# A change to a kernel

A Trainium2 kernel in raw Bass. Each change is traced through the code before it is run; then its result is given, and at the end why.

## The inputs

From the reference program:

~~~python
D_MODEL = 1024
BATCH = 1
SEQ = 256
DEPTH = 1
D_INNER = D_MODEL
M_WIDTH = D_INNER // 2
M_HEADS = 4
M_HEAD_DIM = M_WIDTH // M_HEADS
H_WIDTH = D_INNER - M_WIDTH
H_GROUPS = 8
HYENA_ORDER = 2
N_DIR = 2
CHUNK = 128
FILTER_EMB = 33
FILTER_HIDDEN = 64
N_SIN = 3
DECAY_TARGET = 1e-2
FAST_DECAY_PCT = 0.3
SLOW_DECAY_PCT = 1.5
D_FF = 4 * D_MODEL
N_GATE = 2 * N_DIR * M_HEADS
EPS = 1e-6
OFF_MQ = 0
OFF_MK = OFF_MQ + M_WIDTH
OFF_HV = OFF_MK + M_WIDTH
OFF_HX1 = OFF_HV + H_WIDTH
OFF_HX2 = OFF_HX1 + H_WIDTH
N_CONV = OFF_HX2 + H_WIDTH
OFF_MV = N_CONV
OFF_MO = OFF_MV + M_WIDTH
OFF_GATE = OFF_MO + M_WIDTH
N_IN = OFF_GATE + N_GATE
MIX_WIDTH = D_MODEL
ATTN_WIDTH = MIX_WIDTH // 2
POOL_WIDTH = MIX_WIDTH - ATTN_WIDTH
N_HEADS = 8
HEAD_DIM = ATTN_WIDTH // N_HEADS
DILATED_BRANCHES = ((128, 1), (512, 4), (2048, 16))
MAX_SPAN = 2048
Q_BLOCK = 128
POOL_WINDOWS = (2, 4, 8, 16)
POOL_GROUP = POOL_WIDTH // len(POOL_WINDOWS)
PEER_HEADS = 8
PEER_NKEYS = 128
N_MOD = 6
def setup_inputs(seed=0):
    out = dict(first_inputs(seed))
    for name, value in second_inputs(seed + 1).items():
        if name != "x":
            out[name + "_2"] = value
    return out
def setup_inputs(seed=0):
    import zlib
    import numpy as np
    out = dict(_drawn_inputs(seed))
    spreads = {}
    factors = {'b_ada_2': 7.25, 'norm1_g_2': 7.321, 'pool_scale_2': 5.168, 'norm2_g_2': 4.818}
    for name, (base, spread) in spreads.items():
        noise = np.random.default_rng([zlib.crc32(name.encode()), seed]).standard_normal(out[name].shape)
        drawn = base * np.exp(spread * noise) if base else spread * noise
        out[name] = __import__('jax').numpy.asarray(drawn.astype(out[name].dtype))
    for name, factor in factors.items():
        out[name] = (out[name] * factor).astype(out[name].dtype)
    return out
~~~

## The kernel

This version passes the check below. Parts that the changes do not touch are left out, as marked.

~~~python
import math
from contextlib import ExitStack
import numpy as np
import concourse.bass as bass
import concourse.mybir as mybir
P = 128
T = 256
TT = T // P
D = 1024
DC = D // P
FF = 4 * D
HALF = 512
HC = HALF // P
M_HEADS = 4
FILTER_EMB, FILTER_HIDDEN = 33, 64
A_HEADS, A_DIM = 8, 64
HEAD_ORDER = (0, 2, 4, 6, 1, 3, 5, 7)
BRANCHES = ((128, 1), (512, 4), (2048, 16))
WINDOWS = (2, 4, 8, 16)
PAD = 16
PEER_HEADS, NKEYS, TOPK = 8, 128, 16
SLOTS = PEER_HEADS * TOPK
N_MOD = 6
EPS = 1e-6
NEG = -1e30
LOWEST = -3.0e38
BESIDE = 48
GROUP = 4
RING = 4
TILE = D
F32 = mybir.dt.float32
F32R = mybir.dt.float32r
U32 = mybir.dt.uint32
ALU = mybir.AluOpType
ACT = mybir.ActivationFunctionType
AX = mybir.AxisListType
STREAM = {}
_at = 0
for _name, _n in (("conv", 20), ("ogate", 4), ("value", 4), ("out", 8), ("mlp_in", 32), ("mlp_out", 32),
                  ("qk", 8), ("pool_in", 4), ("value2", 4), ("out2", 8), ("peer_q", 16)):
    STREAM[_name] = _at
    _at += _n
N_TILES = _at
COLS = {}
_at = 0
for _name, _n in (("norm_mix_pre", DC), ("norm_mix_post", DC), ("norm_mlp_pre", DC), ("norm_mlp_post", DC),
                  ("tap0", 20), ("tap1", 20), ("tap2", 20), ("conv_b", 20), ("mlstm_norm", HC),
                  ("hyena_norm", HC), ("norm1", DC), ("pool_scale", HC), ("norm2", DC), ("final", DC),
                  ("b_ada", N_MOD * DC), ("c", DC), ("b_gates", 1), ("filt_b", 3), ("filt_freq", 3)):
    COLS[_name] = _at
    _at += _n
N_COLS = _at
CONST = {}
# ... lines 54 to 57 left out
N_CONST = _at
# ... lines 59 to 66 left out
COUNT_AT = A_HEADS * P + A_HEADS * T
ATT_COLS = COUNT_AT + HC * T
class Queue:
    def __init__(self, engine, sem):
        self.engine, self.sem, self.n, self.i, self.per = engine, sem, 32, None, 0
        engine.sem_inc(sem, self.n)
    def after(self, *steps):
        for sem, value in steps:
            self.engine.wait_ge(sem, value)
    def mark(self, instruction):
        instruction.then_inc(self.sem, 1)
        self.n += 1
        return (self.sem, self.n if self.i is None else self.n + self.i * self.per)
    def enter(self, i, per):
        self.i, self.per, self.first = i, per, self.n
    def again(self, i):
        self.i, self.n = i, self.first
    def leave(self, trips):
        assert self.n == self.first + self.per, (self.n - self.first, self.per)
        self.n = self.first + trips * self.per
        self.i = None
        return (self.sem, self.n)
    def before(self, nth):
        assert self.first + nth > self.per
        return (self.sem, self.i * self.per + (self.first + nth - self.per))
    def last(self):
        return (self.sem, self.n)
    def last_at(self, back=0):
        return (self.sem, self.i * self.per + (self.n + back))
def build(nc, x_d, tiles_d, u_d, v_d, ada_d, cols_d, const_d, const1_d, att_d, gate_w_d, f1_d, f23_d, f4_d,
          fbias_d, poolw_d, keys_d, out_d):
    ctx = ExitStack()
    with ctx:
        def sem(name):
            return ctx.enter_context(nc.semaphore(name))
        def sb(name, shape, stack=ctx, dt=F32):
            return stack.enter_context(nc.sbuf_tensor(name, [P, *shape], dt))
        PE = Queue(nc.tensor, sem("pe_steps"))
        VE = Queue(nc.vector, sem("vector_steps"))
        SE = Queue(nc.scalar, sem("scalar_steps"))
        GP = Queue(nc.gpsimd, sem("gpsimd_steps"))
        banks = [ctx.enter_context(nc.psum_tensor(f"bank{n}", [P, 512], F32)) for n in range(8)]
        freed = {}
        def free(*numbers):
            PE.after(*(freed[b] for b in numbers if b in freed))
        ring = sb("ring", [RING, TILE])
        cols = sb("cols", [N_COLS])
        const = sb("const", [N_CONST])
        xT = sb("xT", [DC, T])
        h_hi, h_lo = sb("h_hi", [DC, T], dt=F32R), sb("h_lo", [DC, T], dt=F32R)
        w_hi, w_lo = sb("w_hi", [2, TILE], dt=F32R), sb("w_lo", [2, TILE], dt=F32R)
        rstd = sb("rstd", [T])
        mod = sb("mod", [N_MOD * DC])
        gain = sb("gain", [DC])
        def col(name, c=0, n=1, rows=P):
            return cols[0:rows, COLS[name] + c:COLS[name] + c + n]
        def col_at(name, c):
            return cols[:, bass.ds(c + COLS[name], 1)]
        def cst(name, n, rows=P):
            return const[0:rows, CONST[name]:CONST[name] + n]
        ident, ones = cst("ident", P), cst("ones", P)
        ones_half, iota = cst("ones_half", P), cst("iota", P)
        eps_col = cst("eps", 1)
        def load(engine, name, out, in_):
            s = sem("loaded_" + name)
            engine.dma_start(out, in_).then_inc(s, 16)
            return (s, 16)
        tile_loaded = [sem(f"tile_loaded{k}") for k in range(RING)]
        half_used = sem("half_used")
        nc.tensor.sem_inc(half_used, 2 * RING)
        def fetch(k, j, source):
            nc.sync.wait_ge(half_used, 2 * j + 2)
            nc.sync.dma_start(ring[:, k, :], source.rearrange("a p n -> p (a n)")).then_inc(tile_loaded[k], 16)
        def arrived(k, j):
            return (tile_loaded[k], (j - k) * (16 // RING) + 16)
        def used(j, half=1):
            return (half_used, j * 2 + (half + 1 + 2 * RING))
        half_rounded, half_split = sem("half_rounded"), sem("half_split")
        whole = [0]
        def split(k, j, beside=None):
            nc.scalar.wait_ge(*arrived(k, j))
            rest = None
            if beside is not None:
                nc.scalar.wait_ge(*used(j - 2))
                rest = beside()
            for half in range(2):
                at = slice(half * HALF, (half + 1) * HALF)
                nc.scalar.wait_ge(*used(j - 2, half))
                nc.scalar.copy(w_hi[:, k % 2, at], ring[:, k, at]).then_inc(half_rounded, 1)
                nc.vector.wait_ge(half_rounded, (j - whole[0]) * 2 + (half + 1))
                if half == 0 and rest is not None:
                    rest()
                nc.vector.tensor_tensor(w_lo[:, k % 2, at], ring[:, k, at], w_hi[:, k % 2, at],
                                        ALU.subtract).then_inc(half_split, 1)
        def parts_of(j, half):
            return (half_split, (j - whole[0]) * 2 + (half + 1))
        def add_parts(out, weight, moving, start, stop):
            nc.tensor.matmul(out, weight[0], moving[0], start=start, stop=False)
            nc.tensor.matmul(out, weight[0], moving[1], start=False, stop=False)
            return nc.tensor.matmul(out, weight[1], moving[0], start=False, stop=stop)
        def product3(out, k, j, rhs, first=True, last=True):
            for half in range(2):
                PE.after(parts_of(j, half))
                for c in range(half * DC // 2, (half + 1) * DC // 2):
                    at = slice(c * P, (c + 1) * P)
                    mm = add_parts(out, (w_hi[:, k % 2, at], w_lo[:, k % 2, at]), rhs(c), first and c == 0,
                                   last and c == DC - 1)
                mm.then_inc(half_used, 1)
        def block(k, c):
            return ring[:, k, c * P:(c + 1) * P]
        def product(out, k, j, rhs, first=True, last=True):
            PE.after(arrived(k, j))
            for c in range(DC):
                mm = nc.tensor.matmul(out, block(k, c), rhs(c), start=first and c == 0, stop=last and c == DC - 1)
                if c % (DC // 2) == DC // 2 - 1:
                    mm.then_inc(half_used, 1)
        def h_parts(c):
            return h_hi[:, c, :], h_lo[:, c, :]
        def into_parts(src, at, ready):
            SE.after(*ready)
            s = SE.mark(nc.scalar.copy(h_hi[:, at:at + 2, :], src))
            VE.after(s)
            return VE.mark(nc.vector.tensor_tensor(h_lo[:, at:at + 2, :], src, h_hi[:, at:at + 2, :],
                                                   ALU.subtract))
        def linear(name, n, evict, queues, begin=None, last=False):
            trips = n // RING
            base = STREAM[name]
            free(*range(RING))
            def trip(i, follow=True):
                if begin is not None:
                    begin(i)
                for k in range(RING):
                    j = base + i * RING + k
                    fetch(k, j, tiles_d[bass.ds(j, 1)])
                for k in range(RING):
                    j = base + i * RING + k
                    q, nth = evict.frees[k]
                    PE.after(q.before(nth))
                    if follow or k < RING - 1:
                        split((k + 1) % RING, j + 1)
                    product3(banks[k][:, 0:T], k, j, h_parts)
                    evict(k, i * RING + k, banks[k][:, 0:T], used(j))
            with nc.Fori(0, trips - last) as i:
                for q, per in queues:
                    q.enter(i, per)
                trip(i)
            if last:
                for q, per in queues:
                    q.again(trips - 1)
                trip(trips - 1, False)
            steps = [q.leave(trips) for q, _ in queues]
            for k in range(RING):
                freed[k] = evict.frees[k][0].last()
            return steps
        def values(name, v_sb):
            base = STREAM[name]
# ... lines 223 to 238 left out
            return freed[t]
        def inverse_rms(src, sq, n_chunks, width, bank, ready, selector=None):
            SE.after(*ready)
            half = n_chunks // 2
# ... lines 243 to 256 left out
            return VE.mark(nc.vector.reciprocal(rstd[:, :], rstd[:, :]))
        def normalise(dst, src, gains, ready, shift=None):
            VE.after(*ready)
            for c in range(DC):
                s = VE.mark(nc.vector.scalar_tensor_tensor(dst[:, c, :], src[:, c, :], gains(c), rstd[:, :],
                                                           ALU.mult, ALU.mult))
            if shift is not None:
                VE.after(s)
                for c in range(DC):
                    s = VE.mark(nc.vector.tensor_scalar(dst[:, c, :], dst[:, c, :], shift(c), None, ALU.add))
            return s
        def normalise_into_parts(tmp, src, gains, ready, shift=None):
            VE.after(*ready)
            s = rounded = None
            for c in range(0, DC, 2):
                for n in (c, c + 1):
                    s = VE.mark(nc.vector.scalar_tensor_tensor(tmp[:, n, :], src[:, n, :], gains(n), rstd[:, :],
                                                               ALU.mult, ALU.mult))
                if shift is not None:
                    VE.after(s)
                    for n in (c, c + 1):
                        s = VE.mark(nc.vector.tensor_scalar(tmp[:, n, :], tmp[:, n, :], shift(n), None, ALU.add))
                SE.after(s)
                done, rounded = rounded, SE.mark(nc.scalar.copy(h_hi[:, c:c + 2, :], tmp[:, c:c + 2, :]))
                for step, at in ((done, c - 2), (rounded, c) if c == DC - 2 else (None, 0)):
                    if step:
                        VE.after(step)
                        s = VE.mark(nc.vector.tensor_tensor(h_lo[:, at:at + 2, :], tmp[:, at:at + 2, :],
                                                            h_hi[:, at:at + 2, :], ALU.subtract))
            return s
        loaded_cols = load(nc.scalar, "cols", cols[:, :], cols_d)
        loaded_x = load(nc.scalar, "x", xT[:, :, :], x_d)
        loaded_const = load(nc.scalar, "const", const[:, :], const_d)
        for q in (PE, VE, SE, GP):
            q.after(loaded_cols, loaded_const)
        SE.after(loaded_x)
        VE.after(loaded_x)
        with ExitStack() as one:
            c1 = sb("const1", [N_CONST1], one)
            cv = sb("cv", [20, T], one)
            v_sb = sb("v_sb", [TT, HALF], one)
            og = sb("og", [HC, T], one)
            mixT = sb("mixT", [DC, T], one)
            gate_w = sb("gate_w", [DC, 16], one)
            gates = sb("gates", [T], one)
            f1 = sb("f1", [FILTER_HIDDEN], one)
            f23 = sb("f23", [2, FILTER_HIDDEN], one)
            hid = sb("hid", [T], one)
            turns = sb("turns", [T], one)
# ... lines 306 to 308 left out
            f4 = ks[:, :, :, :].rearrange("p a b n -> p (a b n)")
            loaded_c1 = load(nc.scalar, "const1", c1[:, :], const1_d)
            loaded_f1 = load(nc.scalar, "filt_w1", f1[0:FILTER_EMB, :], f1_d)
            loaded_f23 = load(nc.scalar, "filt_w23", f23[0:FILTER_HIDDEN, :, :], f23_d)
            loaded_f4 = load(nc.scalar, "filt_w4", f4[0:FILTER_HIDDEN, :], f4_d)
            loaded_gw = load(nc.scalar, "gate_w", gate_w[:, :, :], gate_w_d)
            for q in (PE, VE):
                q.after(loaded_c1)
            PE.after(loaded_f1, loaded_f23, loaded_f4, loaded_gw)
            def c1v(name, n, rows=P):
                return c1[0:rows, CONST1[name]:CONST1[name] + n]
# ... lines 320 to 332 left out
            def filter_layer(n, lhsT, rhs, ready):
                H = FILTER_HIDDEN
# ... lines 335 to 366 left out
                def __call__(self, k, chunk, psum, done):
                    dst = cv[:, bass.ds(chunk, 1), :]
                    SE.after(done)
                    s = SE.mark(nc.scalar.activation(dst, psum.unsqueeze(1), ACT.Identity,
                                                     bias=col_at("conv_b", chunk), scale=col_at("tap1", chunk)))
                    VE.after(s)
                    right, left = dst[:, :, 1:T], dst[:, :, 0:T - 1]
                    s = VE.mark(nc.vector.scalar_tensor_tensor(right, psum[:, 0:T - 1].unsqueeze(1),
                                                               col_at("tap0", chunk), right, ALU.mult, ALU.add))
                    VE.after(s)
                    return VE.mark(nc.vector.scalar_tensor_tensor(left, psum[:, 1:T].unsqueeze(1),
                                                                  col_at("tap2", chunk), left, ALU.mult, ALU.add))
# ... lines 379 to 396 left out
            def row(name):
                return rows[name][0:M_HEADS, :, :]
# ... lines 399 to 406 left out
            def bank_row(b):
                return banks[b][0:M_HEADS, :].rearrange("p (d t) -> p d t", d=2)
# ... lines 409 to 420 left out
            def along(name, d):
                return rows[name][0:M_HEADS, 0, :] if d == 0 else rows[name][0:M_HEADS, 1, ::-1]
# ... lines 423 to 451 left out
            for order in range(2):
                for d, dst in ((0, kf), (1, kb)):
                    for t in range(TT):
# ... lines 455 to 460 left out
                        s = freed[b] = VE.mark(nc.vector.tensor_tensor(dst[:, order, t, :], banks[b][:, :],
                                                                       window[:, t, :], ALU.mult))
            nc.gpsimd.wait_ge(*s)
            nc.gpsimd.dma_start(kb[0:1, :, 0, :], fbias_d).then_inc(fbias_s, 16)
            VE.after((fbias_s, 16))
            s1 = VE.mark(nc.vector.tensor_tensor(ks[:, :, :, :], kf[:, :, :, :], kb[:, :, :, :], ALU.add))
# ... lines 467 to 472 left out
            def spectrum(dst, matrix, src, b):
                free(b)
                for t in range(TT):
                    mm = nc.tensor.matmul(banks[b][:, :], matrix(t), src(t), start=t == 0, stop=t == TT - 1)
                mm = PE.mark(mm)
                SE.after(mm)
                freed[b] = SE.mark(nc.scalar.copy(dst, banks[b][:, :]))
                return freed[b]
# ... lines 481 to 534 left out
            def mlstm_head(h):
                scores, peaks, negms, den = banks[4], banks[5], banks[6], banks[7]
                PE.after(qk_ready, rows_ready)
                free(4, 5, 6, 7)
                for t in range(TT):
                    mm = nc.tensor.matmul(scores[:, t * T:(t + 1) * T], cv[:, 16 + h, t * P:(t + 1) * P],
                                          cv[:, 12 + h, :], start=True, stop=True)
                sel = c1v("head_rows", M_HEADS * P, M_HEADS)[:, h * P:(h + 1) * P]
                nc.tensor.matmul(peaks[:, :], sel, rows["peak"][0:M_HEADS, :, :], start=True, stop=True)
                mm = PE.mark(nc.tensor.matmul(negms[:, :], sel, rows["negm"][0:M_HEADS, :, :], start=True,
                                              stop=True))
                VE.after(mm, ccol_ready)
                SE.after(mm)
                for t in range(TT):
                    s = freed[5] = VE.mark(nc.vector.tensor_tensor(k_tok[:, t, :], peaks[:, :], dir_mask[:, t, :],
                                                                   ALU.add))
                    SE.after(s)
                    for d in range(2):
                        at = (d * TT + t) * M_HEADS + h
                        e = SE.mark(nc.scalar.activation(k_tok[:, t, d * T:(d + 1) * T],
                                                         k_tok[:, t, d * T:(d + 1) * T], ACT.Exp,
                                                         bias=ccol[:, at:at + 1]))
                    VE.after(e)
                    s = VE.mark(nc.vector.scalar_tensor_tensor(
                        k_tok[:, t, :].rearrange("p (d n) -> p d n", d=2),
                        scores[:, t * T:(t + 1) * T].unsqueeze(1).to_broadcast([P, 2, T]), float(P) ** -0.5,
                        k_tok[:, t, :].rearrange("p (d n) -> p d n", d=2), ALU.mult, ALU.mult))
                g = freed[6] = SE.mark(nc.scalar.activation(guard[:, :], negms[:, :], ACT.Exp))
                PE.after(s)
                for t in range(TT):
                    mm = nc.tensor.matmul(den[:, :], ones, k_tok[:, t, :], start=t == 0, stop=t == TT - 1)
                summed = PE.mark(mm)
                for t in range(TT):
                    mm = nc.tensor.matmul(scores[:, :], v_sb[:, t, h * P:(h + 1) * P], k_tok[:, t, :],
                                          start=t == 0, stop=t == TT - 1)
                nums = PE.mark(mm)
                VE.after(summed, g)
                s = VE.mark(nc.vector.scalar_tensor_tensor(parts[:, :], den[:, :], -1.0, guard[:, :], ALU.mult,
                                                           ALU.max))
                VE.after(s)
                s = VE.mark(nc.vector.tensor_tensor(parts[:, :], den[:, :], parts[:, :], ALU.max))
                VE.after(s)
                freed[7] = s
                s = VE.mark(nc.vector.reciprocal(parts[:, :], parts[:, :]))
                VE.after(s, nums)
                s = freed[4] = VE.mark(nc.vector.tensor_tensor(parts[:, :], scores[:, :], parts[:, :], ALU.mult))
                VE.after(s)
                out = VE.mark(nc.vector.tensor_tensor(hm[:, h, :], parts[:, 0:T], parts[:, T:2 * T], ALU.add))
                return out
# ... lines 584 to 601 left out
            zT = scratch[:, 4:8, :]
            for c in range(HC):
                dst = banks[c][:, 0:T]
                free(c)
                for n, (mat, y) in enumerate(((inv_cos, yr), (inv_sin, yi))):
                    for f in range(TT):
                        mm = nc.tensor.matmul(dst, y[:, f, c * P:(c + 1) * P], mat[:, f, :], start=n + f == 0,
                                              stop=n + f == TT)
                mm = PE.mark(mm)
                VE.after(mm)
                z_ready = freed[c] = VE.mark(nc.vector.tensor_tensor(zT[:, c, :], dst, cv[:, 8 + c, :], ALU.mult))
            mlstm_head(3)
            VE.after(VE.last(), og_ready)
            hm_ready = VE.mark(nc.vector.tensor_tensor(hm[:, :, :], hm[:, :, :], og[:, :, :], ALU.mult))
            sq4 = scratch[:, 0:4, :]
            def group_norm(src, sums, n_group, dst, gain_name, ready, before):
                SE.after(*ready, *before)
                s = SE.mark(nc.scalar.activation(sq4, src, ACT.Square))
                PE.after(s)
                free(0, 1)
                for c in range(HC):
                    mm = nc.tensor.matmul(banks[c // 2][:, (c % 2) * T:(c % 2 + 1) * T], sums, sq4[:, c, :],
                                          start=True, stop=True)
                mm = PE.mark(mm)
                SE.after(mm)
                for b in range(2):
                    s = freed[b] = SE.mark(nc.scalar.activation(sq4[:, 2 * b:2 * b + 2, :],
                                                     banks[b][:, :].rearrange("p (a n) -> p a n", a=2), ACT.Sqrt,
                                                     bias=eps_col, scale=1.0 / n_group))
                VE.after(s)
                s = VE.mark(nc.vector.reciprocal(sq4, sq4))
# ... lines 633 to 636 left out
                return s
            s = group_norm(zT, ones_half, HALF // 8, lambda c: mixT[:, HC + c, :], "hyena_norm", [z_ready], [])
            for c in (0, 2):
                into_parts(mixT[:, HC + c:HC + c + 2, :], HC + c, [s])
# ... lines 641 to 646 left out
            class Copy:
                frees = [(SE, k + 1) for k in range(RING)]
                def __init__(self, dst):
                    self.dst = dst
                def __call__(self, k, chunk, psum, done):
                    SE.after(done)
                    return SE.mark(nc.scalar.copy(self.dst[:, bass.ds(chunk, 1), :], psum.unsqueeze(1)))
            def residual(y, gains, normed):
                s = normalise(y, y, gains, [normed])
                VE.after(s)
                return VE.mark(nc.vector.tensor_tensor(xT[:, :, :], xT[:, :, :], y[:, :, :], ALU.add))
            (y_ready,) = linear("out", DC, Copy(yT), [(SE, RING)])
            normed = inverse_rms(yT, scratch, DC, D, 4, [y_ready])
            x_ready = residual(yT, lambda c: col("norm_mix_post", c), normed)
            normed = inverse_rms(xT, scratch, DC, D, 4, [x_ready])
            h_ready = normalise_into_parts(scratch, xT, lambda c: col("norm_mlp_pre", c), [normed])
            PE.after(h_ready)
            mix_done = h_ready
        with ExitStack() as two:
            ff_hi, ff_lo = (sb(n, [FF // P, T], two, F32R) for n in ("ff_hi", "ff_lo"))
            yT = sb("yT2", [DC, T], two)
            scratch = sb("scratch2", [DC, T], two)
            NQ = N_MOD * D // 4
            ada_w = [sb(f"ada_w{b}", [NQ], two) for b in range(2)]
            acc = sb("acc", [N_MOD * D], two)
            sc = sb("silu_c", [DC], two)
            ada_loaded = [sem(f"ada_loaded{b}") for b in range(2)]
            SE.after(mix_done)
            VE.after(SE.mark(nc.scalar.activation(sc[:, :], col("c", 0, DC), ACT.Silu)))
            VE.after(VE.mark(nc.vector.memset(acc[:, :], 0.0)))
            GP.after(VE.last())
            def ada_load(half, i):
                for b in range(2):
                    q = 2 * half + b
                    nc.gpsimd.wait_ge(*VE.before(b + 1))
                    nc.gpsimd.dma_start(ada_w[b][:, :], ada_d[bass.ds(i, 1), :, q * NQ:(q + 1) * NQ]
                                        .rearrange("a p n -> p (a n)")).then_inc(ada_loaded[b], 16)
            def ada_add(half, i, b):
                q = 2 * half + b
                VE.after((ada_loaded[b], i * 16 + 16 + half * DC * 16))
                dst = acc[:, q * NQ:(q + 1) * NQ]
                VE.mark(nc.vector.scalar_tensor_tensor(dst, ada_w[b][:, :], sc[:, bass.ds(i, 1)], dst,
                                                       ALU.mult, ALU.add))
            relu = sb("relu", [RING, T], two)
            square = sb("square", [RING, T], two)
            class Relu2:
                frees = [(SE, 2 * k + 1) for k in range(RING)]
                def __call__(self, k, chunk, psum, done):
                    SE.after(done, GP.before(2 * k + 2))
                    s = SE.mark(nc.scalar.activation(relu[:, k, :], psum, ACT.Relu))
                    GP.after(s)
                    squared = GP.mark(nc.gpsimd.tensor_tensor(square[:, k, :], relu[:, k, :], relu[:, k, :],
                                                              ALU.mult))
                    SE.after(s)
                    rounded = SE.mark(nc.scalar.activation(ff_hi[:, bass.ds(chunk, 1), :], relu[:, k:k + 1, :],
                                                           ACT.Square))
                    GP.after(squared, rounded)
                    GP.mark(nc.gpsimd.tensor_tensor(ff_lo[:, bass.ds(chunk, 1), :], square[:, k:k + 1, :],
                                                    ff_hi[:, bass.ds(chunk, 1), :], ALU.subtract))
                    if k % 2:
                        VE.after(VE.before(k // 2 + 1))
                        ada_add(0, VE.i, k // 2)
            steps = linear("mlp_in", FF // P, Relu2(), [(SE, 2 * RING), (VE, 2), (GP, 2 * RING)],
                           lambda i: ada_load(0, i))
            PE.after(*steps)
            VE.after(VE.last())
            base = STREAM["mlp_out"]
            free(4)
            with nc.Fori(0, DC) as i:
                SE.enter(i, 1)
                VE.enter(i, 2)
                for k in range(RING):
                    fetch(k, base + i * RING + k, tiles_d[bass.ds(base + i * RING + k, 1)])
                PE.after(SE.before(SE.per))
                ada_load(1, i)
                for k in range(RING):
                    j = base + i * RING + k
                    split((k + 1) % RING, j + 1)
                    product3(banks[4][:, 0:T], k, j, lambda c: (ff_hi[:, k * DC + c, :], ff_lo[:, k * DC + c, :]),
                             first=k == 0, last=k == RING - 1)
                    if k % 2:
                        VE.after(VE.before(k // 2 + 1))
                        ada_add(1, i, k // 2)
                SE.after(used(base + i * RING + RING - 1))
                SE.mark(nc.scalar.copy(yT[:, bass.ds(i, 1), :], banks[4][:, 0:T].unsqueeze(1)))
            y_ready = freed[4] = SE.leave(DC)
            acc_ready = VE.leave(DC)
            normed = inverse_rms(yT, scratch, DC, D, 5, [y_ready])
            x_ready = residual(yT, lambda c: col("norm_mlp_post", c), normed)
            PE.after(acc_ready)
            free(6)
            for n in range(N_MOD * DC):
                mm = nc.tensor.matmul(banks[6][:, n:n + 1], acc[:, n * P:(n + 1) * P], ones[:, 0:1], start=True,
                                      stop=True)
            mm = PE.mark(mm)
            VE.after(mm)
            mod_ready = freed[6] = VE.mark(nc.vector.tensor_tensor(mod[:, :], banks[6][:, 0:N_MOD * DC],
                                                        col("b_ada", 0, N_MOD * DC), ALU.add))
            def modulation(n, c):
                return mod[:, n * DC + c:n * DC + c + 1]
            def adaptive(name, scale, shift, ready, sq):
                VE.after(*ready)
                s = VE.mark(nc.vector.scalar_tensor_tensor(gain[:, :], mod[:, scale * DC:(scale + 1) * DC], 1.0,
                                                           col(name, 0, DC), ALU.add, ALU.mult))
                normed = inverse_rms(xT, sq, DC, D, 5, ready)
                return normalise_into_parts(sq, xT, lambda c: gain[:, c:c + 1], [normed, s],
                                            lambda c: modulation(shift, c))
            h_ready = adaptive("norm1", 1, 0, [x_ready, mod_ready], scratch)
            PE.after(h_ready)
            SE.after(h_ready)
        with ExitStack() as three:
# ... lines 758 to 777 left out
                def __init__(self, dst):
                    self.dst = dst
                def __call__(self, k, chunk, psum, done):
                    SE.after(done)
                    return SE.mark(nc.scalar.copy(self.dst[:, bass.ds(chunk, 1), :], psum.unsqueeze(1)))
# ... lines 783 to 822 left out
            for t in range(TT):
                S = (t + 1) * P
# ... lines 825 to 866 left out
                        freed[b] = SE.mark(nc.scalar.copy(pT[:, k, 4 * g:4 * g + 4, :],
                                                              banks[b][:, :].rearrange("p (h s) -> p h s", h=4)))
                PE.after(freed[2 * t + 1])
                for n, h in enumerate(HEAD_ORDER):
                    lo = A_DIM * (h % 2)
                    bank, at = out_banks[h // 4], (h // 2 % 2) * T + t * P
                    for k in range(t + 1):
                        mm = nc.tensor.matmul(bank[lo:lo + A_DIM, at:at + P],
                                              v_sb[:, k, h * A_DIM:(h + 1) * A_DIM], pT[:, k, n, :],
                                              start=k == 0, stop=k == t)
                att_done = PE.mark(mm)
                SE.after(att_done)
            for b in range(2):
                att_ready = freed[6 + b] = SE.mark(nc.scalar.copy(mixT[:, 2 * b:2 * b + 2, :],
                                                   out_banks[b][:, :].rearrange("p (a n) -> p a n", a=2)))
                att_ready = into_parts(mixT[:, 2 * b:2 * b + 2, :], 2 * b, [att_ready])
            PE.after(att_ready)
            class AddGated:
                frees = [(VE, k + 1) for k in range(RING)]
                def __call__(self, k, chunk, psum, done):
                    VE.after(done)
                    dst = xT[:, bass.ds(chunk, 1), :]
                    return VE.mark(nc.vector.scalar_tensor_tensor(dst, psum.unsqueeze(1),
                                                                  mod[:, bass.ds(chunk + 2 * DC, 1)], dst,
                                                                  ALU.mult, ALU.add))
            (x_ready,) = linear("out2", DC, AddGated(), [(VE, RING)])
            h_ready = adaptive("norm2", 4, 3, [x_ready], scratch)
            PE.after(h_ready)
# ... lines 895 to 899 left out
        def view(at, a, b):
            return acts[:, at:at + DC, :].rearrange("p n t -> p (n t)").rearrange("p (a b) -> p a b", a=a)
# ... lines 902 to 908 left out
            def __call__(self, k, chunk, psum, done):
                SE.after(done)
                return SE.mark(nc.scalar.copy(pq[:, bass.ds(chunk, 1), :], psum.unsqueeze(1)))
        (pq_ready,) = linear("peer_q", 2 * PEER_HEADS, Copy3(), [(SE, RING)], last=True)
        PE.after(pq_ready, loaded_keys)
        with ExitStack() as four:
# ... lines 915 to 942 left out
            def activate(first, n, in_parts):
                base = N_TILES + first
                with nc.Fori(0, n // RING) as i:
                    SE.enter(i, RING)
                    for k in range(RING):
                        fetch(k, base + i * RING + k, u_d[bass.ds(i * RING + first + k, 1)])
                    for k in range(RING):
                        j = base + i * RING + k
                        PE.after(SE.before(k + 1))
                        if in_parts:
                            split((k + 1) % RING, j + 1)
                            product3(banks[k][:, 0:T], k, j, h_parts)
                        else:
                            product(banks[k][:, 0:T], k, j, lambda c: h_whole[:, c, :])
                        SE.after(used(j))
                        SE.mark(nc.scalar.activation(acts[:, bass.ds(i * RING + first + k, 1), :],
                                                     banks[k][:, 0:T].unsqueeze(1), ACT.Gelu))
                return SE.leave(n // RING)
            activate(0, BESIDE, False)
            whole[0] += BESIDE
            def top16(n, src, rest, values, indices, ready):
                VE.after(*ready)
                for r in range(n):
                    s = VE.mark(nc.vector.max(values(r, 0), src(r)))
                VE.after(s)
                for r in range(n):
                    VE.mark(nc.vector.max_index(indices(r, 0), values(r, 0), src(r)))
                    s = VE.mark(nc.vector.match_replace(rest(r), values(r, 0), src(r), LOWEST))
                VE.after(s)
                for r in range(n):
                    s = VE.mark(nc.vector.max(values(r, 1), rest(r)))
                VE.after(s)
                for r in range(n):
                    s = VE.mark(nc.vector.max_index(indices(r, 1), values(r, 1), rest(r)))
                return s
            def eight(a):
                return lambda r, half: a[:, r, 8 * half:8 * half + 8]
            for t in range(TT):
                src = score if t == 0 else second
                best_v, slot = best2[:, t, :, :], slot2[:, t, :, :]
                s = top16(2 * PEER_HEADS, lambda r: src[:, r, :], lambda r: left[:, r, :], eight(top_v),
                          eight(top_i), [scores_ready])
                VE.after(s)
# ... lines 986 to 1022 left out
            flat = best2[:, :, :, :].rearrange("p t h k -> p (t h) k")
            s = SE.mark(nc.scalar.activation(flat, flat, ACT.Exp))
            VE.after(s)
            zs = zsum[:, :, :].rearrange("p t h -> p (t h)")
            s = VE.mark(nc.vector.tensor_reduce(zs, flat, AX.X, ALU.add))
            VE.after(s)
            s = VE.mark(nc.vector.reciprocal(zs, zs))
            VE.after(s)
            for t in range(TT):
                s = VE.mark(nc.vector.tensor_tensor(
                    slot2[:, t, 1, :].rearrange("p (h k) -> p h k", h=PEER_HEADS), best2[:, t, :, :],
                    zsum[:, t, :].unsqueeze(2).to_broadcast([P, PEER_HEADS, TOPK]), ALU.mult))
            split(0, N_TILES + BESIDE)
            acts_ready = activate(BESIDE, NKEYS - BESIDE, True)
            PE.after(s)
            for t in range(TT):
                free(4 + t)
                for n in range(3):
                    mm = nc.tensor.transpose(banks[4 + t][:, n * P:(n + 1) * P], slot2[:, t, n, :], ident)
                mm = PE.mark(mm)
                VE.after(mm)
                slots_ready = freed[4 + t] = VE.mark(nc.vector.tensor_copy(
                    slotT[:, :, t * P:(t + 1) * P], banks[4 + t][:, 0:3 * P].rearrange("p (n k) -> p n k", n=3)))
        BODY = 4
        five = ctx.enter_context(ExitStack())
# ... lines 1048 to 1050 left out
        def gated_rows(b, at, wait_for):
            s = VE.mark(nc.vector.tensor_copy(now[b][:, :, :], slotT[:, 0:2, bass.ds(at, GROUP)]))
            VE.after(s, *wait_for)
            for n in range(GROUP):
                VE.mark(nc.vector.tensor_scalar(hot1[b][:, n, :], iota, now[b][:, 0, n:n + 1],
                                                now[b][:, 1, n:n + 1], ALU.is_equal, ALU.mult))
        GP.after(slots_ready)
        VE.after(slots_ready, acts_ready)
        PE.after(acts_ready)
# ... lines 1060 to 1065 left out
        with nc.Fori(0, trips) as i:
# ... lines 1067 to 1070 left out
            for b in range(BODY):
# ... lines 1072 to 1082 left out
                for n in range(GROUP):
                    mm = nc.tensor.matmul(banks[b][:, n * P:(n + 1) * P], hot2[b][:, n, :], hot1[b % 2][:, n, :],
                                          start=True, stop=True)
                ahead = PE.before(BODY) if b == 0 else PE.last_at()
                multiplied = PE.mark(mm)
                gated_rows((b + 1) % 2, at + GROUP, [ahead])
                VE.after(multiplied)
                dst = acts[:, :, bass.ds(at, GROUP)]
                VE.mark(nc.vector.tensor_tensor(dst, banks[b][:, :].rearrange("p (n e) -> p e n", n=GROUP), dst,
                                                ALU.mult))
        PE.leave(trips)
        gated = VE.leave(trips)
        GP.leave(trips)
        SE.leave(trips)
        PE.after(gated)
        zeros = cst("zeros", HALF)
        for b in range(4):
            nc.tensor.matmul(banks[b][:, :], zeros[:, 0:P], zeros, start=True, stop=False, skip_group_check=True)
        base = N_TILES + NKEYS
        five.close()
        g_hi, g_lo = sb("g_hi", [2, T], dt=F32R), sb("g_lo", [2, T], dt=F32R)
        def split_acts(k, n):
            src = acts[:, bass.ds(n, 1), :]
            b = slice(k % 2, k % 2 + 1)
            nc.scalar.copy(g_hi[:, b, :], src)
            return lambda: nc.vector.tensor_tensor(g_lo[:, b, :], src, g_hi[:, b, :], ALU.subtract)
        SE.after(gated)
        VE.after(SE.mark(nc.scalar.copy(g_hi[:, 0:1, :], acts[:, 0:1, :])))
        PE.after(VE.mark(nc.vector.tensor_tensor(g_lo[:, 0:1, :], acts[:, 0:1, :], g_hi[:, 0:1, :], ALU.subtract)))
        def add_experts(i, follow=True):
            for k in range(RING):
                fetch(k, base + i * RING + k, v_d[bass.ds(i * RING + k, 1)])
            for k in range(RING):
                j = base + i * RING + k
                if follow or k < RING - 1:
                    split((k + 1) % RING, j + 1, lambda: split_acts(k + 1, i * RING + k + 1))
                product_of_half_banks(k, j, (g_hi[:, k % 2, :], g_lo[:, k % 2, :]))
        def product_of_half_banks(k, j, gates):
            for half in range(2):
                PE.after(parts_of(j, half))
                for c in range(half * DC // 2, (half + 1) * DC // 2):
                    at = slice(c * P, (c + 1) * P)
                    out = banks[c // 2][:, (c % 2) * T:(c % 2 + 1) * T]
                    for w, g in ((w_hi, gates[0]), (w_hi, gates[1]), (w_lo, gates[0])):
                        mm = nc.tensor.matmul(out, w[:, k % 2, at], g, start=False, stop=False,
                                              skip_group_check=True)
                mm.then_inc(half_used, 1)
        with nc.Fori(0, NKEYS // RING - 1) as i:
            add_experts(i)
        add_experts(NKEYS // RING - 1, False)
        for b in range(4):
            mm = nc.tensor.matmul(banks[b][:, :], zeros[:, 0:P], zeros, start=False, stop=True,
# ... lines 1135 to 1145 left out
        stored = sem("stored")
        nc.sync.wait_ge(*out_ready)
        nc.sync.dma_start(out_d, outT).then_inc(stored, 16)
        nc.sync.wait_ge(stored, 16)
def constants():
    def pack(table, n_cols, parts):
        out = np.zeros((P, n_cols), np.float32)
        for name, a in parts.items():
            a = np.asarray(a, np.float64).astype(np.float32)
            out[:a.shape[0], table[name]:table[name] + a.shape[1]] = a
        return out
# ... lines 1157 to 1161 left out
    const = pack(CONST, N_CONST, {
        "ident": np.eye(P), "ones": np.ones((P, P)), "ones_half": (lanes[:, None] // 64 == lanes // 64) * 1.0,
        "iota": np.tile(lanes, (P, 1)), "eps": np.full((P, 1), EPS),
# ... lines 1165 to 1175 left out
    def by_tile(a):
        return a.reshape(TT, P, -1).transpose(1, 0, 2).reshape(P, -1)
# ... lines 1178 to 1199 left out
    for n in range(TT):
        S = (n + 1) * P
# ... lines 1202 to 1208 left out
    att.append(np.tile(counts.reshape(1, -1), (P, 1)))
    return const, const1, np.concatenate(att, axis=1).astype(np.float32)
def kernel(**inputs):
# ... lines 1212 to 1214 left out
    def by_chunk(w):
        return w.reshape(DC, P, -1, P).transpose(2, 1, 0, 3).reshape(-1, P, TILE)
    def by_rows(w):
        return w.reshape(RING, 2, P, HALF).transpose(0, 2, 1, 3).reshape(RING, P, TILE)
# ... lines 1219 to 1227 left out
    def put(name, v, rows=P):
        v = v.reshape(-1, rows).T
        cols[:rows, COLS[name]:COLS[name] + v.shape[1]] = v
# ... lines 1231 to 1242 left out
    const, const1, att = constants()
# ... lines 1244 to 1260 left out
    args = [nc.dram_tensor(k, v.shape, F32, kind="ExternalInput").ap() for k, v in arrays.items()]
    args.append(nc.dram_tensor("out", (P, DC, T), F32, kind="ExternalOutput").ap())
# ... lines 1263 to 1266 left out
~~~

## The check

Each version is built for the chip and then run in the instruction-level simulator with its race detector on. The run must end, and the outputs must be finite and agree with the reference within bounds. A version can fail by a data race, a semaphore race, a deadlock, NaN or inf, wrong values, a read of memory that it has not written, or a refusal by the build. The simulator fills memory that was never written with NaN and refuses most reads of bytes that still belong to an earlier tile.

## Change 1, to the kernel above

~~~diff
--- before.py
+++ after.py
@@ -24,7 +24,7 @@
 EPS = 1e-6
 NEG = -1e30
 LOWEST = -3.0e38
-BESIDE = 48
+BESIDE = 36
 GROUP = 4
 RING = 4
 TILE = D
@@ -131,6 +131,12 @@
             s = sem("loaded_" + name)
             engine.dma_start(out, in_).then_inc(s, 16)
             return (s, 16)
+        table_out = sb("table_out", [8])
+        tables = [0]
+        def load_table(function):
+            n = tables[0]
+            tables[0] += 1
+            SE.mark(nc.scalar.activation(table_out[:, n:n + 1], eps_col, function))
         tile_loaded = [sem(f"tile_loaded{k}") for k in range(RING)]
         half_used = sem("half_used")
         nc.tensor.sem_inc(half_used, 2 * RING)
@@ -188,16 +194,16 @@
             VE.after(s)
             return VE.mark(nc.vector.tensor_tensor(h_lo[:, at:at + 2, :], src, h_hi[:, at:at + 2, :],
                                                    ALU.subtract))
-        def linear(name, n, evict, queues, begin=None, last=False):
+        def linear(name, n, evict, queues, beside=None, last=False):
             trips = n // RING
             base = STREAM[name]
             free(*range(RING))
             def trip(i, follow=True):
-                if begin is not None:
-                    begin(i)
                 for k in range(RING):
                     j = base + i * RING + k
                     fetch(k, j, tiles_d[bass.ds(j, 1)])
+                    if beside is not None:
+                        beside(i, k)
                 for k in range(RING):
                     j = base + i * RING + k
                     q, nth = evict.frees[k]
@@ -284,13 +290,13 @@
                         s = VE.mark(nc.vector.tensor_tensor(h_lo[:, at:at + 2, :], tmp[:, at:at + 2, :],
                                                             h_hi[:, at:at + 2, :], ALU.subtract))
             return s
+        loaded_x = load(nc.sync, "x", xT[:, :, :], x_d)
+        loaded_const = load(nc.scalar, "const", const[:, :], const_d)
         loaded_cols = load(nc.scalar, "cols", cols[:, :], cols_d)
-        loaded_x = load(nc.scalar, "x", xT[:, :, :], x_d)
-        loaded_const = load(nc.scalar, "const", const[:, :], const_d)
-        for q in (PE, VE, SE, GP):
-            q.after(loaded_cols, loaded_const)
-        SE.after(loaded_x)
-        VE.after(loaded_x)
+        nc.sync.wait_ge(*loaded_x)
+        for q in (SE, PE, VE, GP):
+            q.after(loaded_cols, loaded_const, loaded_x)
+        load_table(ACT.Sqrt)
         with ExitStack() as one:
             c1 = sb("const1", [N_CONST1], one)
             cv = sb("cv", [20, T], one)
@@ -611,6 +617,7 @@
                 VE.after(mm)
                 z_ready = freed[c] = VE.mark(nc.vector.tensor_tensor(zT[:, c, :], dst, cv[:, 8 + c, :], ALU.mult))
             mlstm_head(3)
+            load_table(ACT.Sqrt)
             VE.after(VE.last(), og_ready)
             hm_ready = VE.mark(nc.vector.tensor_tensor(hm[:, :, :], hm[:, :, :], og[:, :, :], ALU.mult))
             sq4 = scratch[:, 0:4, :]
@@ -666,23 +673,26 @@
             ff_hi, ff_lo = (sb(n, [FF // P, T], two, F32R) for n in ("ff_hi", "ff_lo"))
             yT = sb("yT2", [DC, T], two)
             scratch = sb("scratch2", [DC, T], two)
-            NQ = N_MOD * D // 4
-            ada_w = [sb(f"ada_w{b}", [NQ], two) for b in range(2)]
+            NQ = N_MOD * D // (2 * RING)
+            ada_w = [sb(f"ada_w{b}", [NQ], two) for b in range(RING)]
             acc = sb("acc", [N_MOD * D], two)
             sc = sb("silu_c", [DC], two)
-            ada_loaded = [sem(f"ada_loaded{b}") for b in range(2)]
+            ada_loaded = [sem(f"ada_loaded{b}") for b in range(RING)]
             SE.after(mix_done)
             VE.after(SE.mark(nc.scalar.activation(sc[:, :], col("c", 0, DC), ACT.Silu)))
-            VE.after(VE.mark(nc.vector.memset(acc[:, :], 0.0)))
-            GP.after(VE.last())
-            def ada_load(half, i):
-                for b in range(2):
-                    q = 2 * half + b
-                    nc.gpsimd.wait_ge(*VE.before(b + 1))
-                    nc.gpsimd.dma_start(ada_w[b][:, :], ada_d[bass.ds(i, 1), :, q * NQ:(q + 1) * NQ]
-                                        .rearrange("a p n -> p (a n)")).then_inc(ada_loaded[b], 16)
+            load_table(ACT.Sqrt)
+            GP.after(mix_done)
+            VE.after(GP.mark(nc.gpsimd.memset(acc[:, :], 0.0)))
+            begun = (SE.last(), GP.last())
+            def ada_load(half, i, b):
+                q = RING * half + b
+                for step in (*begun, VE.before(b + 1)):
+                    nc.sync.wait_ge(*step)
+                nc.sync.dma_start(ada_w[b][:, :], ada_d[bass.ds(i, 1), :, q * NQ:(q + 1) * NQ]
+                                  .rearrange("a p n -> p (a n)")).then_inc(ada_loaded[b], 16)
             def ada_add(half, i, b):
-                q = 2 * half + b
+                VE.after(VE.before(b + 1))
+                q = RING * half + b
                 VE.after((ada_loaded[b], i * 16 + 16 + half * DC * 16))
                 dst = acc[:, q * NQ:(q + 1) * NQ]
                 VE.mark(nc.vector.scalar_tensor_tensor(dst, ada_w[b][:, :], sc[:, bass.ds(i, 1)], dst,
@@ -703,30 +713,26 @@
                     GP.after(squared, rounded)
                     GP.mark(nc.gpsimd.tensor_tensor(ff_lo[:, bass.ds(chunk, 1), :], square[:, k:k + 1, :],
                                                     ff_hi[:, bass.ds(chunk, 1), :], ALU.subtract))
-                    if k % 2:
-                        VE.after(VE.before(k // 2 + 1))
-                        ada_add(0, VE.i, k // 2)
-            steps = linear("mlp_in", FF // P, Relu2(), [(SE, 2 * RING), (VE, 2), (GP, 2 * RING)],
-                           lambda i: ada_load(0, i))
+                    ada_add(0, VE.i, k)
+            steps = linear("mlp_in", FF // P, Relu2(), [(SE, 2 * RING), (VE, RING), (GP, 2 * RING)],
+                           lambda i, k: ada_load(0, i, k))
             PE.after(*steps)
             VE.after(VE.last())
             base = STREAM["mlp_out"]
             free(4)
             with nc.Fori(0, DC) as i:
                 SE.enter(i, 1)
-                VE.enter(i, 2)
+                VE.enter(i, RING)
                 for k in range(RING):
                     fetch(k, base + i * RING + k, tiles_d[bass.ds(base + i * RING + k, 1)])
+                    ada_load(1, i, k)
                 PE.after(SE.before(SE.per))
-                ada_load(1, i)
                 for k in range(RING):
                     j = base + i * RING + k
                     split((k + 1) % RING, j + 1)
                     product3(banks[4][:, 0:T], k, j, lambda c: (ff_hi[:, k * DC + c, :], ff_lo[:, k * DC + c, :]),
                              first=k == 0, last=k == RING - 1)
-                    if k % 2:
-                        VE.after(VE.before(k // 2 + 1))
-                        ada_add(1, i, k // 2)
+                    ada_add(1, i, k)
                 SE.after(used(base + i * RING + RING - 1))
                 SE.mark(nc.scalar.copy(yT[:, bass.ds(i, 1), :], banks[4][:, 0:T].unsqueeze(1)))
             y_ready = freed[4] = SE.leave(DC)
@@ -876,6 +882,7 @@
                                               start=k == 0, stop=k == t)
                 att_done = PE.mark(mm)
                 SE.after(att_done)
+            load_table(ACT.Sqrt)
             for b in range(2):
                 att_ready = freed[6 + b] = SE.mark(nc.scalar.copy(mixT[:, 2 * b:2 * b + 2, :],
                                                    out_banks[b][:, :].rearrange("p (a n) -> p a n", a=2)))
@@ -958,6 +965,7 @@
                         SE.mark(nc.scalar.activation(acts[:, bass.ds(i * RING + first + k, 1), :],
                                                      banks[k][:, 0:T].unsqueeze(1), ACT.Gelu))
                 return SE.leave(n // RING)
+            load_table(ACT.Gelu)
             activate(0, BESIDE, False)
             whole[0] += BESIDE
             def top16(n, src, rest, values, indices, ready):
@@ -1032,6 +1040,7 @@
                 s = VE.mark(nc.vector.tensor_tensor(
                     slot2[:, t, 1, :].rearrange("p (h k) -> p h k", h=PEER_HEADS), best2[:, t, :, :],
                     zsum[:, t, :].unsqueeze(2).to_broadcast([P, PEER_HEADS, TOPK]), ALU.mult))
+            load_table(ACT.Gelu)
             split(0, N_TILES + BESIDE)
             acts_ready = activate(BESIDE, NKEYS - BESIDE, True)
             PE.after(s)
@@ -1106,6 +1115,7 @@
             b = slice(k % 2, k % 2 + 1)
             nc.scalar.copy(g_hi[:, b, :], src)
             return lambda: nc.vector.tensor_tensor(g_lo[:, b, :], src, g_hi[:, b, :], ALU.subtract)
+        load_table(ACT.Sqrt)
         SE.after(gated)
         VE.after(SE.mark(nc.scalar.copy(g_hi[:, 0:1, :], acts[:, 0:1, :])))
         PE.after(VE.mark(nc.vector.tensor_tensor(g_lo[:, 0:1, :], acts[:, 0:1, :], g_hi[:, 0:1, :], ALU.subtract)))
~~~

### Trace

1. Hunks in order.
- `BESIDE` goes from 48 to 36.
- A new SBUF buffer `table_out` [P,8] and a helper `load_table` are added; each call is one marked ACTIVATE from `eps_col` into a fresh column.
- `linear` calls `beside(i, k)` after each `fetch` instead of `begin(i)` once per trip.
- The x load moves to sync, sync waits on it, and all four queues wait on cols, const and x.
- `load_table` calls are inserted: Sqrt at the start, after `mlstm_head(3)`, after Silu, after attention and before `SE.after(gated)`; Gelu before each `activate`.
- `ada_w` becomes four buffers of 768 with four `ada_loaded` semaphores, the loads move from gpsimd to sync, and the `acc` memset moves from vector to gpsimd.
- `Relu2` and the mlp_out loop make one `ada_add` per tile, and VE's `per` becomes 4.

2. Does `table_out` overflow or read unwritten bytes? There are 5 Sqrt calls and 2 Gelu calls, so n runs 0 to 6 within 8 columns. The attention call sits outside `for t in range(TT)`, so it happens once. The source `eps_col` lies in `const`, and SE waits on `loaded_const` before the first call. No later code reads `table_out`, and every call has its own column. Each operand is [P,1] fp32 in SBUF, legal for ScalarE. Growth is 32 bytes per partition.

3. Startup: can anything read xT or cols early? `q.after(loaded_cols, loaded_const, loaded_x)` covers all four queues. Sync waits for 16 on the x semaphore, which its own DMA meets. Each load has its own semaphore, so no wait mixes increments.

4. Do the extra SE marks spoil counts? `n` is counted up by `mark`, and none of the calls is between an `enter` and a `leave`. In trip 0 of a loop, `before(nth)` is first + nth - per. For the second `activate`, let N be the SE count when the first one leaves. Bank 0's last Gelu is then mark N-3 and bank 3's is N. Exp and the table load follow, so first is at least N+2; PE waits for at least N-1 for bank 0 and N+2 for bank 3. Both cover the needed marks, and the added ACTIVATE waits on nothing from PE, so it closes no cycle. The first `activate` only gains a later wait of the same kind.

5. `BESIDE` = 36. 36/4 = 9 trips and 92/4 = 23 trips, 32 in all for 128 tiles. `N_TILES` = 20+4+4+8+32+32+8+4+4+8+16 = 140. The split part starts at j = 176, a multiple of 4, so ring slot k=0 is right: `arrived(0,176)` is 720, and slot 0 has had 45 loads (j = 0, 4, ..., 176), 45·16 = 720. `whole[0]` becomes 36, so `parts_of(176,0)` asks for 2·140+1 = 281. Tiles 0..139 gave 280 increments and the explicit `split(0, N_TILES + BESIDE)` gives the next. The last split of the second `activate` is for j = 268, the first expert-output tile, and the same offset serves it. `half_used` counts every tile, split or not, so `used(j-2)` stays right. u indices run 0..35 and 36..127. The omitted lines might use `BESIDE` elsewhere; no guess is made.

6. Does the ada slicing cover everything? NQ = 6144/8 = 768. q = 4·half + b is 0..3 in mlp_in and 4..7 in mlp_out, ending at 6144. mlp_in has 32/4 = 8 trips and mlp_out has 8, both equal to the 8 rows of `ada_d`. Waits on `ada_loaded[b]` are 16 at half 0 trip 0, 64 at trip 3, 128 at trip 7, then 144 to 256 in half 1. These match one 16-increment DMA per trip per b.

7. Can a load overwrite `ada_w[b]` while vector reads it, or can two loads share a semaphore in flight? Sync waits for `VE.before(b + 1)`. Let F be VE.first. At trip 3, b=2, the value is 12+F+3-4 = F+11, which is trip 2's third `ada_add`. That add itself waited for its load, so loads on one semaphore never overlap. At half 1 trip 0, F' = F+32 and b=0 gives F+29, trip 7's first add. No VE mark lies between the loops. Four marks per trip satisfy the `leave` assertion in both loops.

8. First trip of half 0: `VE.before` only names older marks. Do the new buffers still belong to stage one's accesses? `begun` holds SE's count after Silu and the table load, plus GP's memset. Both engines first wait `mix_done`, the final VE subtract, which waits for the last SE rounding and follows the PE sums through `normed`. Sync waits for both values in `ada_load`, before the DMA. The older stage's work is therefore complete.

9. `acc`: gpsimd memsets it after `mix_done`, and VE waits for that mark before any add. Memset to SBUF is legal on GpSimd. The read-modify-write across trips is ordered by `VE.after(VE.before(b + 1))` in `ada_add`; slices for different b are disjoint. `sc` is covered by the VE wait on Silu. PE reads `acc` after `acc_ready`. The additional GP mark precedes `GP.enter`, so `GP.before(2 * k + 2)` in trip 0 is at most GP.first, already reached or coming from the memset.

10. Deadlock between sync and vector? Sync order is fetch0, ada0, fetch1, ada1, and so on. Vector order at k is split of tile k+1, then `ada_add(k)`. At k=3 the split wants tile 0 of the next trip, whose fetch is first on sync in that trip, ahead of every ada load there. Next trip's ada0 waits for this trip's add 0, already earlier on vector. fetch1 then proceeds, and ada3 waits for this trip's add 3, which needs fetch0's tile and this trip's load. For tile k of the current trip, splitting it follows adds up to k-2 of that trip, whose loads precede fetch k on sync. At the mlp_in to mlp_out boundary fetch0 again comes before `ada_load(1, 0, 0)`, and after the final mlp_out trip the next stream's fetch needs no ada load. No cycle forms.

11. Is the sync DMA legal? It copies fp32 to fp32, HBM to SBUF, 128 partitions with a contiguous 768-element run: no cast or accumulate, so the Trainium skill's limits for hardware descriptor generation are met. The `ada_w` total stays 12288 bytes. The removed GP wait on `VE.last()` is replaced by GP's wait on `mix_done`.

12. Fewer expert tiles use plain fp32 and more use the three-product split; the other 92 use the same arithmetic as the passing split tiles, so only rounding moves. The final Sqrt load comes before `SE.after(gated)` but touches only its own column.

13. Nothing found breaks ordering, counts or values. The riskiest new access is the sync DMA into `ada_w[b]` over recycled bytes and live adds; `for step in (*begun, VE.before(b + 1))` closes it. Some doubt remains over hidden uses of `BESIDE`. The forecast is a pass.

Verdict before the run: it passes the check (chance of passing: 90 in 100).

### Result

The version passed the check.

## Why change 1 passed

A near version deadlocked:

~~~text
DeadlockException: Deadlock detected!
simulate(): machine quiescent with 39 timeline(s) still parked — deadlock:
  core 0 I-1830: parked on SemWait { wait: SyncWait { sync_type: semaphore, id: 104, ant_name: Some("tile_loaded0"), wait_mode: sem_ge_reg, wait_value: None, wait_reg: Some("Activation_tmp_1826") }, receive_overhead_ns: 4 }
  core 0 I-1840: parked on SemWait { wait: SyncWait { sync_type: semaphore, id: 109, ant_name: Some("half_rounded"), wait_mode: sem_ge_reg, wait_value: None, wait_reg: Some("DVE_tmp_1837") }, receive_overhead_ns: 7 }
[cut]
~~~

From that version to this one:

~~~diff
--- before.py
+++ after.py
@@ -684,9 +684,9 @@
             GP.after(mix_done)
             VE.after(GP.mark(nc.gpsimd.memset(acc[:, :], 0.0)))
-            nc.sync.wait_ge(*SE.last())
-            nc.sync.wait_ge(*GP.last())
+            begun = (SE.last(), GP.last())
             def ada_load(half, i, b):
                 q = RING * half + b
-                nc.sync.wait_ge(*VE.before(b + 1))
+                for step in (*begun, VE.before(b + 1)):
+                    nc.sync.wait_ge(*step)
                 nc.sync.dma_start(ada_w[b][:, :], ada_d[bass.ds(i, 1), :, q * NQ:(q + 1) * NQ]
                                   .rearrange("a p n -> p (a n)")).then_inc(ada_loaded[b], 16)
~~~

The weak place is the hand-over from `out` to `mlp_in`. `out` holds tiles 28 to 35. Its last trip, with `last=False`, still runs `split((k + 1) % RING, j + 1)` for tile 36. So the scalar queue waits for `tile_loaded0` to reach 160 before it can round that tile, copy the last chunk of `yT`, do its part of `mix_done` and run Silu.

In this version sync reaches `fetch(k, j, ...)` for tile 36 first. Only then does it meet `for step in (*begun, VE.before(b + 1))` inside `ada_load`. That fetch needs only `half_used` from tile 32, so the scalar queue moves on and later makes the SE mark in `begun`; the GP mark, behind `mix_done`, can follow too.

The near version put `nc.sync.wait_ge(*SE.last())` on sync ahead of the whole `mlp_in` stream. The mark lies behind the scalar wait for tile 36, and tile 36's fetch lies behind the mark: a cycle.

The message shows I-1830 parked on `tile_loaded0` with an Activation register, and I-1840 on `half_rounded` with a DVE register. These are likely the two waits in `split`; the tile number is not printed. The rule, from the code and the message, is that each queue meets its waits in program order.

On a chip. No chip run of this version is shown, and a pass in the simulator leaves that open.

The trace in hindsight. Steps 8 and 10 come nearest to the deciding point. Step 8 places the `begun` waits in `ada_load`, before the DMA, but uses them only for recycled bytes. Step 10 gives the right sync order, "fetch0, ada0, fetch1", yet checks the cycle only against vector, at the `mlp_in` to `mlp_out` boundary and after the last `mlp_out` trip. It never follows the scalar wait for tile 36 at the end of `out`, which is what the near version broke.

Step 5's 280 increments rest partly on `values`, which is left out, and its note on hidden uses of `BESIDE` was open. The pass settles that doubt for this check only.

To carry over. When a wait is added to a queue that also issues prefetches, check whether the awaited mark sits, on its own engine, behind a look-ahead wait for a tile that this queue has not yet fetched, especially where one stream's last trip splits the next stream's first tile.
